# A change to a kernel

A Trainium2 kernel in raw Bass. Each change is traced through the code before it is run; then its result is given, and at the end why.

## The inputs

From the reference program:

~~~python
D_MODEL = 1024
BATCH = 1
SEQ = 1024
DEPTH = 1
DEC_BATCH = 8
DEC_SEQ = 8
PAST_LEN = 2048
PAGE_SIZE = 128
HEAD_DIM = 64
N_ATT_HEADS = 12
ATT_WIDTH = N_ATT_HEADS * HEAD_DIM
CONV_WIDTH = D_MODEL - ATT_WIDTH
MIX_WIDTH = ATT_WIDTH + CONV_WIDTH
CONV_K = 31
DILATED_BRANCHES = ((128, 1), (512, 4), (2048, 16))
MAX_WINDOW = 2048
N_BUCKETS = 32
MAX_EXACT = N_BUCKETS // 2
MAX_DISTANCE = 2048
N_MEM = 256
X_HEADS = 4
X_HEAD_DIM = D_MODEL // X_HEADS
D_FF = -(-(8 * D_MODEL) // (3 * 256)) * 256
EPS = 1e-6
ATT_SCALE = HEAD_DIM ** -0.5
X_SCALE = X_HEAD_DIM ** -0.5
kernel_name = 'hybrid_dilated_conformer_decoder_step'
_drawn_inputs = setup_inputs
def setup_inputs(seed: int = 0) -> dict:
    key = jax.random.key(seed)
    ks = jax.random.split(key, 32)
    f32 = jnp.float32
    buf_len = min(MAX_WINDOW, PAST_LEN)
    def nrm(k, shape, scale=1.0):
        return jax.random.normal(k, shape, f32) * scale
    def gain(k, shape):
        return 1.0 + 0.05 * jax.random.normal(k, shape, f32)
    return {
        'x_prompt': nrm(ks[0], (BATCH, SEQ, D_MODEL)),
        'x_sample': nrm(ks[1], (DEC_BATCH, DEC_SEQ, D_MODEL)),
        'mem_prompt': nrm(ks[2], (BATCH, N_MEM, D_MODEL)),
        'cache_win_k': nrm(ks[3], (DEPTH, DEC_BATCH, buf_len, N_ATT_HEADS, HEAD_DIM)),
        'cache_win_v': nrm(ks[4], (DEPTH, DEC_BATCH, buf_len, N_ATT_HEADS, HEAD_DIM)),
        'cache_conv': nrm(ks[5], (DEPTH, DEC_BATCH, CONV_K - 1, CONV_WIDTH), 0.5),
        'cache_mem_k': nrm(ks[6], (DEPTH, DEC_BATCH, N_MEM, X_HEADS, X_HEAD_DIM)),
        'cache_mem_v': nrm(ks[7], (DEPTH, DEC_BATCH, N_MEM, X_HEADS, X_HEAD_DIM)),
        'rpb_table': nrm(ks[8], (N_BUCKETS, N_ATT_HEADS), 0.5),
        'norm_mix_g': gain(ks[9], (DEPTH, D_MODEL)),
        'w_in': nrm(ks[10], (DEPTH, D_MODEL, 3 * ATT_WIDTH + 2 * CONV_WIDTH), D_MODEL ** -0.5),
        'conv_w': nrm(ks[11], (DEPTH, CONV_K, CONV_WIDTH), CONV_K ** -0.5),
        'conv_b': nrm(ks[12], (DEPTH, CONV_WIDTH), 0.02),
        'conv_ln_g': gain(ks[13], (DEPTH, CONV_WIDTH)),
        'conv_ln_b': nrm(ks[14], (DEPTH, CONV_WIDTH), 0.02),
        'w_out': nrm(ks[15], (DEPTH, MIX_WIDTH, D_MODEL), MIX_WIDTH ** -0.5),
        'norm_x_g': gain(ks[16], (DEPTH, D_MODEL)),
        'norm_mem_g': gain(ks[17], (DEPTH, D_MODEL)),
        'w_xq': nrm(ks[18], (DEPTH, D_MODEL, X_HEADS * X_HEAD_DIM), D_MODEL ** -0.5),
        'w_xk': nrm(ks[19], (DEPTH, D_MODEL, X_HEADS * X_HEAD_DIM), D_MODEL ** -0.5),
        'w_xv': nrm(ks[20], (DEPTH, D_MODEL, X_HEADS * X_HEAD_DIM), D_MODEL ** -0.5),
        'w_xo': nrm(ks[21], (DEPTH, X_HEADS * X_HEAD_DIM, D_MODEL), (X_HEADS * X_HEAD_DIM) ** -0.5),
        'norm_ffn_g': gain(ks[22], (DEPTH, D_MODEL)),
        'w_ffn_gate': nrm(ks[23], (DEPTH, D_MODEL, D_FF), D_MODEL ** -0.5),
        'w_ffn_up': nrm(ks[24], (DEPTH, D_MODEL, D_FF), D_MODEL ** -0.5),
        'w_ffn_down': nrm(ks[25], (DEPTH, D_FF, D_MODEL), D_FF ** -0.5),
        'norm_final_g': gain(ks[26], (D_MODEL,)),
    }
def setup_inputs(seed=0):
    import zlib
    import numpy as np
    out = dict(_drawn_inputs(seed))
    spreads = {}
    factors = {'conv_b': 4.631, 'conv_ln_g': 2.787, 'conv_ln_b': 8.0, 'norm_x_g': 8.0}
    for name, (base, spread) in spreads.items():
        noise = np.random.default_rng([zlib.crc32(name.encode()), seed]).standard_normal(out[name].shape)
        drawn = base * np.exp(spread * noise) if base else spread * noise
        out[name] = __import__('jax').numpy.asarray(drawn.astype(out[name].dtype))
    for name, factor in factors.items():
        out[name] = (out[name] * factor).astype(out[name].dtype)
    return out
~~~

## The kernel

This version passes the check below. Parts that the changes do not touch are left out, as marked.

~~~python
import math
from contextlib import ExitStack
import numpy as np
import concourse.bass as bass
from concourse import mybir
F32 = mybir.dt.float32
F32R = mybir.dt.float32r
ALU = mybir.AluOpType
ACT = mybir.ActivationFunctionType
AX = mybir.AxisListType
P = 128
D = 1024
# ... lines 13 to 50 left out
def layer_step(nc, A):
    ctx = ExitStack()
    with ctx:
# ... lines 54 to 321 left out
        xq_ready = sem("xq_ready")
        xq_done = sem("xq_done")
        xs_ready = sem("xs_ready")
        xmx_done = sem("xmx_done")
        xe_done = sem("xe_done")
        xn_done = sem("xn_done")
        xt_turned = sem("xt_turned")
        xt_done = sem("xt_done")
        xv_ready = sem("xv_ready")
        xv_hi = sem("xv_hi")
        xv_lo = sem("xv_lo")
        c_in = [sem(f"c_in{i}") for i in range(5)]
        cq_ready = sem("cq_ready")
        xf_full = [sem(f"xf_full{i}") for i in range(2)]
        xf_free = [sem(f"xf_free{i}") for i in range(2)]
        cs_ready = sem("cs_ready")
        c_act = sem("c_act")
        c_dve = sem("c_dve")
        co_hi = sem("co_hi")
        def own_head(h, src):
            return src[:, 0:2 * P].rearrange("p (c b r) -> p c b r", c=2, b=4)[:, :, :, NI * h:NI * h + NI]
        f_ready = sem("f_ready")
        f_tanh = sem("f_tanh")
        f_gate = sem("f_gate")
        f_gated = sem("f_gated")
        f_silu = sem("f_silu")
        f_whole = sem("f_whole")
        f_factor = sem("f_factor")
        f_hi = sem("f_hi")
        f_lo = sem("f_lo")
        d_ready = sem("d_ready")
        d_added = sem("d_added")
        y_scaled = sem("y_scaled")
        y_turned = [sem(f"y_turned{i}") for i in range(2)]
        y_done = [sem(f"y_done{i}") for i in range(2)]
        def proj_products(slot, rhs_hi, rhs_lo, groups, banks, chunks=KC):
            out = []
            for g, (t0, n) in enumerate(groups):
                for kc in range(chunks):
                    for m, (w, r) in enumerate(((w_hi, rhs_hi), (w_hi, rhs_lo), (w_lo, rhs_hi))):
                        out.append((g, banks[g][:, 0:n], w[slot][:, kc * P:(kc + 1) * P],
                                    r[:, kc, t0:t0 + n], kc == 0 and m == 0,
                                    kc == chunks - 1 and m == 2))
            return out
        TURNS = ((0, 3), (3, 6), (6, 9))
        FACTOR_BANKS = (bank[6], bank[7], bank[5])
        GLU = [(n, g) for g in range(3) for n in range(2)] + [(n, g) for n in range(2, 4) for g in range(3)]
        TURN_AFTER = {(0, 0): 3, (0, 2): 4, (1, 1): 5, (1, 2): 6, (2, 1): 7, (2, 2): 8}
        def glu_out(e):
            n, g = GLU[e]
            return (t_done if n % 2 else a_done), 3 * (n // 2) + g + 1
        def glu_count(e):
            return sum(g < 2 for n, g in GLU[:e + 1])
        QKV = range(FIRST_QKV, FIRST_QKV + 3 * PAIRS)
        CONV_TILES = 12
        CONV_UNITS = [(tap, c) for tap in range(TAPS) for c in range(2)]
        SUM_TILE, SQ_TILE = FIRST_QKV + 12, FIRST_QKV + 15
        def conv_units(n, g):
            at = 3 * (n - FIRST_QKV) + g
            if at >= 3 * CONV_TILES:
                return range(0)
            return range(len(CONV_UNITS) * at // (3 * CONV_TILES), len(CONV_UNITS) * (at + 1) // (3 * CONV_TILES))
        def turned_in(n):
            c, which = divmod(n - 1 - FIRST_QKV, 3)
            return (c, which) if n > FIRST_QKV and which < 2 else None
        STEPS, UNITS = 4 * PAIRS, 2 * PAIRS
        def chunks(d):
            a = d % 4
            return [(h, 0, 0, (a + 1) * P, 0, a, h) for h in range(2)] \
                + [(h, 1, (a + 1) * P, 512, 0, 7 - a, 2 + h) for h in range(2)] \
                + [(h, 2, (a + 1) * P + 512, (4 - a) * P, 512, 7 - a, h) for h in range(2)]
        def segment(d, s):
            a = d % 4
            return slice(0, (a + 1) * P) if s == 0 else slice((a + 1) * P, 9 * P)
        FILL = {}
# ... lines 397 to 418 stand in the diff
                for i in range(2, 4):
                    FILL["K1", u, i] = len(FILL)
        number("P", STEPS - 1, 5)
        number("O", STEPS - 1, 1)
        number("PS", UNITS - 1, 3)
        number("OS", UNITS - 1, 1)
        number("OT", UNITS - 1, 1)
        FILLS = [len(range(b, len(FILL), 3)) for b in range(3)]
        KEY_DMAS = (2, 2, 4)
        VALUE_DMAS = 6
        def member(u, g):
            return 2 * (u // 4) + g // 2, 2 * (u % 4) + g % 2
        def member_columns(g):
            return slice(P * (g // 2), P * (g // 2) + P)
        NEW_TILES = ((0, 4), (4, 8), (8, 11))
        XU = XH * QT
        def beside_step(v):
            n, odd = divmod(v, 2)
            parts = []
            if not odd and 1 <= n <= 8:
                parts.append(("S", n - 1, 0))
            if not odd and n in (5, 9):
                parts.append(("C", n // 9, 0))
            if n < 8:
                parts += [("K", n, 2 * odd), ("K", n, 2 * odd + 1)]
            elif 9 <= n < 17:
                parts.append(("W" if odd else "V", n - 9, 0))
            return parts
        XFILL = {}
        for v in range(XU + 2):
            for part in beside_step(v):
                if part[0] != "S":
                    XFILL[part] = len(XFILL)
        def xfill(kind, n, i=0):
            f = XFILL[kind, n, i]
            return bank[5 + f % 2], f % 2, f // 2
        def c_place(kind, n):
            return (n % 4, n // 4 + 1) if kind == "K" else ((4, 0, 1, 2)[n % 4], n // 4 + (3 if n % 4 else 1))
        block = ctx.enter_context(nc.Block())
        @block.sync
        def _(sp_):
            def hold(s, value):
                sp_.wait_ge(s, value)
                sp_.sem_inc(tick, 1)
            def load_w(n, src):
                slot, use = weight_turn(n)
                if n >= 2:
                    sp_.wait_ge(w_ready[slot], use - 1)
                sp_.dma_start(w_raw[slot][:, :].rearrange("p (k c) -> p k c", c=P), src)\
                   .then_inc(w_loaded[slot], 16)
            def w_cols(w, c0):
                return w[:, c0:c0 + P].rearrange("(k p) c -> p k c", p=P)
            x_p, x_s = A["x_prompt"], A["x_sample"]
            def load_x(t):
                if t < QT:
                    sp_.dma_start(x_nat[t], x_p[t * P:(t + 1) * P, :]).then_inc(x_in[t], 16)
                else:
                    sp_.dma_start(x_nat[t][0:TS, :], x_s).then_inc(x_in[t], 16)
            load_x(0)
            sp_.dma_start(g_mix[:, :], A["norm_mix_g"].partition_broadcast(P)).then_inc(gmix_loaded, 16)
            load_x(1)
            load_x(2)
            load_w(0, w_cols(A["w_in"], 3 * AW))
            load_w(1, w_cols(A["w_in"], 3 * AW + CW))
            for t in range(3, QT + 1):
                load_x(t)
            sp_.dma_start(table[:, :], A["rpb_table"].rearrange("b h -> h b"),
                           allow_slow_non_contiguous=True).then_inc(tab_loaded, 16)
            sp_.wait_ge(pool_step, 4)
            sp_.dma_start(vec_nat[0:TAPS, :], A["conv_w"]).then_inc(vec_loaded, 16)
            for r, name in ((32, "conv_b"), (33, "conv_ln_g"), (34, "conv_ln_b")):
                sp_.dma_start(vec_nat[r:r + 1, :], A[name]).then_inc(vec_loaded, 16)
            for r, name in ((0, "norm_x_g"), (8, "norm_ffn_g"), (16, "norm_final_g")):
                sp_.dma_start(gain_nat[r:r + KC, :], A[name]).then_inc(vec_loaded, 16)
            for g in range(2):
# ... lines 494 to 499 left out
            def load_qkv(n):
                c, which = divmod(n - FIRST_QKV, 3)
# ... lines 502 to 532 left out
            for n in range(FIRST_QKV + 3, FIRST_QKV + 3 * PAIRS):
                load_qkv(n)
                c, which = divmod(n - FIRST_QKV - 5, 3)
# ... lines 536 to 553 left out
            def cached(rows, u, b):
                p, e = divmod(u, 4)
# ... lines 556 to 578 left out
            def keys_turned(u, j):
                f = FILL[f"K{j}", u, 1 if j == 2 else 3]
# ... lines 581 to 611 left out
            for u in range(UNITS):
# ... lines 613 to 627 left out
                if u:
                    f = FILL["OS", u - 1, 0]
# ... lines 630 to 635 left out
                elif u == UNITS - 3:
# ... lines 637 to 654 left out
            f = FILL["OS", UNITS - 1, 0]
# ... lines 656 to 666 left out
            def load_c(kind, n):
                e, h = divmod(n, XH)
# ... lines 669 to 694 left out
            for n in range(8):
                if n == 0:
                    sp_.wait_ge(xs_ready, QT)
                elif n < 4:
# ... lines 699 to 746 left out
        def _(pool):
# ... lines 748 to 783 left out
            def spread_sums(d):
                if d:
                    f = FILL["P", d - 1, 4]
# ... lines 787 to 797 left out
            def split_m(i):
# ... lines 799 to 802 left out
                else:
                    f = FILL["OS", UNITS - 1, 0]
# ... lines 805 to 827 left out
        def _(pe):
# ... lines 829 to 892 left out
            for n in QKV:
# ... lines 894 to 896 left out
                for g, out, w, r, start, stop in proj_products(slot, h_hi, h_lo, GROUPS, banks):
# ... lines 898 to 900 left out
                    elif start:
# ... lines 902 to 905 left out
                    elif stop:
                        last.then_inc(w_used[slot], 1)
                    if not stop:
                        continue
                    if n == FIRST_QKV and g == 0:
                        pe.wait_ge(u_done, 6)
                        for c in range(2):
                            pe.transpose(bank[6][0:TS, c * P:(c + 1) * P], u_new[:, c, :], ident[:, :])
                            last = pe.transpose(bank[6][0:HIST, CW + c * P:CW + (c + 1) * P],
                                                u_p[:, c, TP:TP + HIST], ident[:, :])
                        last.then_inc(vec_turned, 1)
                    if turned_in(n):
                        turn_kv(*turned_in(n), g)
                    if n == SUM_TILE and g < 2:
                        if g == 0:
                            pe.wait_ge(kv_done, 2 * (n - FIRST_QKV))
                            pe.wait_ge(ln_step, 1)
                            ln_sum(y_conv, 0)
                            ln_sum(y_conv, 1)
                        else:
                            pe.wait_ge(ln_step, 3)
                            ln_sum(y_conv, 2)
                    if n == SQ_TILE and g < 2:
                        if g == 0:
                            pe.wait_ge(kv_done, 2 * (n - FIRST_QKV))
                            pe.wait_ge(ln_act, 2)
                            ln_sum(ln_sq, 0)
                            ln_sum(ln_sq, 1)
                        else:
                            pe.wait_ge(ln_act, 3)
                            ln_sum(ln_sq, 2)
            def fill(kind, at, i=0):
                f = FILL[kind, at, i]
                if f >= 3:
                    pe.wait_ge(t_free[f % 3], f // 3)
                return bank[4 + f % 3], t_full[f % 3]
            def emptied(kind, at, count):
                for i in range(max(0, count - 3), count):
                    f = FILL[kind, at, i]
                    pe.wait_ge(t_free[f % 3], f // 3 + 1)
            def turn_keys(u, j, fills):
                q = 3 * u + j
                if 0 in fills:
                    pe.wait_ge(kn_in[q % 2], 16 * sum(KEY_DMAS[p % 3] for p in range(q % 2, q + 1, 2)))
                for i in fills:
                    out, full = fill(f"K{j}", u, i)
                    for k in range(4):
                        g, t = (i, k) if j < 2 else (2 * i + k // 2, k % 2)
                        last = pe.transpose(out[:, k * P:(k + 1) * P], kb[q % 2][:, g % 2, t, member_columns(g)],
                                            ident[:, :])
                    last.then_inc(full, 1)
            def sample_scores(u, j):
                emptied(f"K{j}", u, 2 if j == 2 else 4)
                if 3 * u + j:
                    pe.wait_ge(sr_done, 3 * u + j)
                else:
                    pe.wait_ge(kv_done, 36)
                for g in range(4):
                    c, b = member(u, g)
                    keys = kt2[:, g, :] if j == 2 else kt01[:, g, :]
                    last = pe.matmul(bank[7][32 * g:32 * g + 32, 0:256 if j == 2 else 512], q_blk[:, c, b, :], keys,
                                     start=True, stop=True)
                if j == 2:
                    for g in (0, 2):
                        c, b = member(u, g)
                        last = pe.matmul(bank[7][32 * g:32 * g + 64, 256:256 + TS],
                                         q_blk[:, c, b:b + 2, :].rearrange("p b r -> p (b r)"),
                                         k_T[c][:, TP:T], start=True, stop=True)
                last.then_inc(st_ready, 1)
            def scores(d):
                c = d // 4
                for m, (h, _, _, n, key0, qb, at) in enumerate(chunks(d)):
                    if m >= 4:
                        pe.wait_ge(sc_free, 6 * d + m - 3)
                    elif d:
                        pe.wait_ge(sc_free, 6 * (d - 1) + (m + 5 if m < 2 else m + 1))
# ... lines 982 to 989 stand in the diff
                        h, at = divmod(k, 9)
                        last = pe.transpose(out[:, (k - 4 * i) * P:(k - 4 * i + 1) * P], sp[:, h, at * P:(at + 1) * P],
                                            ident[:, :])
                    if i == 4:
                        pe.wait_ge(rr_spread, 4 * d + 4)
                        for s in range(2):
                            last = pe.transpose(out[:, (2 + s) * P:(3 + s) * P], rrec[:, s, :], ident[:, :])
                    last.then_inc(full, 1)
            def values(d):
                c, a = divmod(d, 4)
                emptied("P", d, 5)
                out, full = fill("O", d)
                for s, qb in enumerate((a, 7 - a)):
                    for k in range(qb + 1):
                        for h in range(2):
                            at = 9 * h + (a + 1) * s + k
                            last = pe.matmul(out[HD * h:HD * h + HD, s * P:(s + 1) * P],
                                             v_nat[c][:, k, HD * h:HD * h + HD], p_T[:, at * P:(at + 1) * P],
                                             start=k == 0, stop=k == qb)
                last.then_inc(full, 1)
            def turn_sample_p(u, fills=range(3)):
                pe.wait_ge(sx_done, u + 1)
                for i in fills:
                    t0, t1 = NEW_TILES[i]
                    out, full = fill("PS", u, i)
                    for t in range(t0, t1):
                        n = P if t < KT else TS
                        last = pe.transpose(out[0:n, (t - t0) * P:(t - t0 + 1) * P], srow[:, t * P:t * P + n], ident[:, :])
                    last.then_inc(full, 1)
            def sample_values(u):
                emptied("PS", u, 3)
                last_unit = u == UNITS - 1
                pe.wait_ge(vn_in, 16 * VALUE_DMAS * (u + 1))
                if last_unit:
                    pe.wait_ge(vn_early_in, 16 * 2)
                out, full = fill("OS", u)
                for t in range(KT + 1):
                    for g in range(4):
                        c = member(u, g)[0]
                        place = vn_early if last_unit and t < EARLY else vn
                        keys = place[:, g % 2, t, member_columns(g)] if t < KT else vs_nat[:, c * P:(c + 1) * P]
                        last = pe.matmul(out[32 * g:32 * g + 32, 0:P], pT_s[:, t, 32 * g:32 * g + 32], keys,
                                         start=t == 0, stop=t == KT)
                last.then_inc(full, 1)
            def turn_sample_out(u):
                emptied("OS", u, 1)
                out, full = fill("OT", u)
                pe.transpose(out[:, 0:P], o_sb[:, :], ident[:, :]).then_inc(full, 1)
            pe.wait_ge(qkv_done, 9 * PAIRS)
# ... lines 1039 to 1053 stand in the diff
                    if u:
                        sample_values(u - 1)
                    sample_scores(u, 2)
                else:
                    sample_scores(u, 0)
                    turn_keys(u, 1, [0, 1])
                if d:
                    values(d - 1)
                if not second:
                    turn_keys(u, 1, [2, 3])
                if second and u:
                    turn_sample_out(u - 1)
            turn_p(STEPS - 1)
            values(STEPS - 1)
            turn_sample_p(UNITS - 1)
            sample_values(UNITS - 1)
            def turn_x_again(t):
                rows = P if t < QT else TS
                if t % 3 == 0:
                    pe.wait_ge(x_loaded[t // 3], 48)
                for j in range(2):
                    if t:
                        pe.wait_ge(xr_done[j], t)
                    for k in range(4):
                        last = pe.transpose(bank[6 + j][:, k * P:k * P + rows],
                                            x_again[t][0:rows, (4 * j + k) * P:(4 * j + k + 1) * P],
                                            ident[0:rows, 0:rows])
                    last.then_inc(xr_turned, 1)
            def turn_memory(t):
                pe.wait_ge(m_step, 6 + t)
                for j in range(2):
                    if t:
                        pe.wait_ge(m_lo_done, j + 1)
                    else:
                        pe.wait_ge(xr_done[j], QT + 1)
                    for k in range(4):
                        last = pe.transpose(bank[6 + j][:, k * P:(k + 1) * P],
                                            mn[t][:, (4 * j + k) * P:(4 * j + k + 1) * P], ident[:, :])
                    last.then_inc(m_turned, 1)
            def project_memory(j):
                slot, use = m_place("M", j)
                pe.wait_ge(w_ready[slot], use)
                if j < 2:
                    pe.wait_ge(m_lo_done, 4)
                else:
                    pe.wait_ge(m_kv_done, j - 1)
                if j == 7:
                    pe.wait_ge(n_rms, 2)
                for _, out, w, r, start, stop in proj_products(slot, m_hi, m_lo, ((0, NM),),
                                                               [bank[6 + j % 2]]):
                    last = pe.matmul(out, w, r, start=start, stop=stop)
                last.then_inc(w_used[slot], 1)
            def turn_mem(j):
                pe.wait_ge(m_read, j + 1)
                src = m_v[j // 2 % 2] if j % 2 else mk_T[:, j // 2, :]
                for t in range(2):
                    last = pe.transpose(bank[6 + j % 2][:, t * P:(t + 1) * P],
                                        src[:, t * P:(t + 1) * P], ident[:, :])
                last.then_inc(m_kv_turned, 1)
            def project(kind, j, ready, free, beside_it):
                slot, use = m_place(kind, j)
                pe.wait_ge(w_ready[slot], use)
                for g in range(3):
                    free(g)
                    products = proj_products(slot, g_hi, g_lo, GROUPS[g:g + 1], residual_banks[j % 2][g:g + 1])
                    for third in range(3):
                        for _, out, w, r, start, stop in products[8 * third:8 * third + 8]:
                            last = pe.matmul(out, w, r, start=start, stop=stop)
                        if third == 2:
                            last.then_inc(*((ready, 1) if g < 2 else (w_used[slot], 1)))
                        beside_it(g, third)
            def project_stream(n0, turns, step, rhs, banks, groups, free, ready, free_per, base=0):
                prods = [proj_products(s, *rhs, groups, banks[s]) for s in range(2)]
                ng = len(groups)
                with pe.Fori(0, turns) as i:
# ... lines 1129 to 1159 left out
            def project_out(j):
                def free(g):
                    if j == 0:
                        pe.wait_ge(cv_lo, KC * (g + 1))
                    elif j == 1:
# ... lines 1165 to 1181 left out
            def project_q(j):
                def free(g):
                    if j == 0:
                        pe.wait_ge(n_lo, KC * (g + 1))
                    elif j == 1:
# ... lines 1187 to 1199 left out
            for kind, j in M_TILES:
                if kind == "O":
                    project_out(j)
                elif kind == "M":
# ... lines 1204 to 1262 left out
            for v in range(XU + 3):
                if v < XU:
                    h, qb = divmod(v, QT)
# ... lines 1266 to 1293 left out
                for kind, n, i in beside_step(v):
                    if kind == "K":
                        turn_c_keys(n, i)
                    elif kind == "S":
                        c_scores(n)
                    elif kind == "C":
                        turn_c_p(n)
                    elif kind == "V":
# ... lines 1302 to 1326 left out
            def first_gate_up(n):
                for g in range(3):
                    pe.wait_ge(fn_lo, KC * (g + 1))
                    for k in range(2):
# ... lines 1331 to 1340 left out
                        elif (g, k) == (1, 1):
# ... lines 1342 to 1367 left out
            def turn_y(t, j):
# ... lines 1369 to 1371 left out
                elif j == 1 and t >= 3:
# ... lines 1373 to 1385 left out
                if t + 4 <= QT:
                    turn_y(t + 4, 0)
        @block.scalar
        def _(act):
            act.wait_ge(pool_step, 5)
            act.activation(first_root[:, :], eps[:, :], ACT.Sqrt)
            for t in range(QT + 1):
                rows, at = (P if t < QT else TS), slice(t, t + 1)
                act.wait_ge(x_in[t], 16)
                act.activation(squares_of_x[0:rows, :], x_nat[t][0:rows, :], ACT.Square,
                               accum_out=ssq[0:rows, at]).then_inc(x_rms, 1)
                act.wait_ge(x_rms, 2 * t + 1)
                act.activation(rms[0:rows, at], ssq[0:rows, at], ACT.Sqrt, bias=eps[0:rows, 0:1],
                               scale=1.0 / D).then_inc(x_rms, 1)
                for tt in ([t - 1] if t else []) + ([t] if t == QT else []):
                    n = P if tt < QT else TS
                    for j in range(2):
                        act.wait_ge(x_turned, 2 * tt + j + 1)
                        src = bank[4 + 2 * (tt % 2) + j][:, :].rearrange("p (k n) -> p k n", k=4)[:, :, 0:n]
                        act.activation(h_hi[:, 4 * j:4 * j + 4, tt * P:tt * P + n], src, ACT.Copy)\
                           .then_inc(hi_done, 1)
            for e, (n, g) in enumerate(GLU):
                slot, use = weight_turn(n)
                t0, w = GROUPS[g]
                if g < 2:
                    act.wait_ge(glu_ready, glu_count(e))
                else:
                    act.wait_ge(w_used[slot], use)
                if n >= 2:
                    act.wait_ge(u_done, g + 1)
                if n % 2 == 0:
                    act.activation(a_half[:, t0:t0 + w], bank[e % 4][:, 0:w], ACT.Copy, scale=0.5).then_inc(a_done, 1)
                else:
                    act.activation(tanh_g[:, t0:t0 + w], bank[e % 4][:, 0:w], ACT.Tanh, scale=0.5).then_inc(t_done, 1)
            act.wait_ge(vec_turned, 3)
            act.activation(us_nat[:, :], bank[6][0:TS, 0:CW], ACT.Copy).then_inc(un_done, 1)
            act.activation(up_nat[:, :], bank[6][0:HIST, CW:2 * CW], ACT.Copy).then_inc(un_done, 1)
            def read_kv(c, which, j):
                r = 6 * c + 3 * which + j
                src, (t0, t1) = bank[6 + r % 2], TURNS[j]
                act.wait_ge(kv_turned, r + 1)
                if r == 3:
                    act.wait_ge(s1a_over, 1)
                if not which and c and j == 0:
                    act.wait_ge(k_out, 16 * c)
                dst, new = (v_nat[c], vs_nat) if which else (k_nat, ks_nat)
                full = min(t1, QT)
                last = act.activation(dst[:, t0:full, :], src[:, 0:P * (full - t0)].rearrange("p (t c) -> p t c", c=P),
                                      ACT.Copy)
                if t1 > QT:
                    last = act.activation(new[0:TS, c * P:(c + 1) * P], src[0:TS, P * 2:P * 3], ACT.Copy)
                last.then_inc(kv_done, 1)
            def swish_half(c):
                for g, (t0, n) in enumerate(GROUPS):
                    act.wait_ge(ln_step, 10 + 3 * c + g + 1)
                    act.activation(ln_sq[:, c, t0:t0 + n], y_conv[:, c, t0:t0 + n], ACT.Identity,
                                   bias=half_vec[:, c, 1:2], scale=half_vec[:, c, 0:1]).then_inc(ln_act, 1)
                    act.wait_ge(ln_act, 5 + 2 * (3 * c + g) + 1)
                    act.activation(ln_th[c][:, t0:t0 + n], ln_sq[:, c, t0:t0 + n], ACT.Tanh).then_inc(ln_act, 1)
            for n in QKV:
                if n == SUM_TILE + 1:
                    for c in range(2):
                        act.wait_ge(ln_step, 6 + c)
                        act.activation(ln_sq[:, c, :], y_conv[:, c, :], ACT.Square).then_inc(ln_act, 1)
                if n == SQ_TILE:
                    for g, (t0, w) in enumerate(GROUPS):
                        act.wait_ge(ln_sums, 3 + g + 1)
                        act.activation(ln_sd[:, t0:t0 + w], bank[6 + g % 2][:, 0:w], ACT.Sqrt, bias=eps[:, 0:1],
                                       scale=1.0 / CW).then_inc(ln_act, 1)
                if turned_in(n):
                    for j in range(3):
                        read_kv(*turned_in(n), j)
                        if n == SQ_TILE + 1 and j < 2:
                            swish_half(j)
            def filled(kind, at, i=0):
                f = FILL[kind, at, i]
                act.wait_ge(t_full[f % 3], f // 3 + 1)
                return bank[4 + f % 3], t_free[f % 3]
            def turned_p(d):
                for i in range(5):
                    src, free = filled("P", d, i)
                    if i == 4 and d:
                        f = FILL["O", d - 1, 0]
                        act.wait_ge(t_free[f % 3], f // 3 + 1)
                    act.activation(p_T[:, 4 * i * P:4 * i * P + 512], src[:, :], ACT.Copy).then_inc(free, 1)
            def turned_last_keys(u):
                if u:
                    act.wait_ge(st_ready, 3 * u)
                for i in range(2):
                    src, free = filled("K2", u, i)
                    act.activation(kt2[:, 2 * i:2 * i + 2, :].rearrange("p b n -> p (b n)"), src[:, :], ACT.Copy)\
                        .then_inc(free, 1)
            def softmax(d):
                for e in range(4):
                    h, s = e % 2, e // 2
                    act.wait_ge(nm_ready, 4 * d + e + 1)
                    act.activation(sp[:, h, segment(d, s)], sp[:, h, segment(d, s)], ACT.Exp, bias=nmax[:, h, s:s + 1],
                                   accum_out=rsum[:, h, s:s + 1]).then_inc(ex_done, 1)
            def sample_softmax(u):
                act.wait_ge(snm_done, 2 * u + 2)
                act.activation(srow[:, :], srow[:, :], ACT.Exp, bias=snm[:, 0:1], accum_out=srs[:, 0:1])\
                   .then_inc(sx_done, 1)
            def turned_sample_p(u):
                for i, (t0, t1) in enumerate(NEW_TILES):
                    src, free = filled("PS", u, i)
                    full = min(t1, KT)
                    last = act.activation(pT_s[:, t0:full, :], src[:, 0:(full - t0) * P]
                                          .rearrange("p (t n) -> p t n", n=P), ACT.Copy)
                    if t1 > KT:
                        last = act.activation(pT_s[0:TS, KT, :], src[0:TS, (KT - t0) * P:(KT - t0 + 1) * P], ACT.Copy)
                    last.then_inc(free, 1)
            for d in range(STEPS):
                u, second = divmod(d, 2)
                if u and not second:
                    sample_softmax(u - 1)
                if d:
                    turned_p(d - 1)
                if second:
                    turned_last_keys(u)
                elif u:
                    turned_sample_p(u - 1)
                softmax(d)
            turned_p(STEPS - 1)
            sample_softmax(UNITS - 1)
            turned_sample_p(UNITS - 1)
            def attended_hi(g):
                t0, n = GROUPS[g]
                for k in range(KC):
                    act.activation(g_hi[:, k, t0:t0 + n], xT[:, k, t0:t0 + n], ACT.Copy).then_inc(cv_hi, 1)
            act.wait_ge(ln_step, 22)
            act.wait_ge(v_out, 96)
            f = FILL["O", STEPS - 1, 0]
            act.wait_ge(t_free[f % 3], f // 3 + 1)
            attended_hi(0)
            attended_hi(1)
            f = FILL["OT", UNITS - 1, 0]
            act.wait_ge(t_free[f % 3], f // 3 + 1)
            attended_hi(2)
            for t in range(QT + 1):
                n = P if t < QT else TS
                if t in (0, 2, 5):
                    act.wait_ge(cv_lo, KC * (1 + (0, 2, 5).index(t)))
                act.wait_ge(xr_turned, 2 * t + 1)
                act.activation(xT[:, 0:4, t * P:t * P + n],
                               bank[6][:, :].rearrange("p (k n) -> p k n", k=4)[:, :, 0:n],
                               ACT.Copy).then_inc(xr_done[0], 1)
            act.wait_ge(m_in, 48)
            for t in range(2):
                if t:
                    act.wait_ge(m_step, 2 * t)
                act.activation(tools_x["sq"][0][:, 0:D], mn[t], ACT.Square, accum_out=m_ssq[:, t:t + 1]).then_inc(m_step, 1)
                act.wait_ge(m_step, 2 * t + 1)
                act.activation(m_rms[:, t:t + 1], m_ssq[:, t:t + 1], ACT.Sqrt, bias=eps[:, 0:1], scale=1.0 / D)\
                   .then_inc(m_step, 1)
            def square(tools, turn, i, s):
                act.wait_ge(r_added, 6 * i + (30 * turn + 6 + 3 * s + 3))
                act.sem_inc(tick, 1)
                act.activation(tools["sq"][s][:, :], xT[:, 2 * i + s, :], ACT.Square).then_inc(r_squared, 1)
            def squares(tools, turn):
                with act.Fori(0, KC // 2) as i:
                    for s in range(2):
                        square(tools, turn, i, s)
            def root(tools, turn):
                act.wait_ge(n_sum, turn + 1)
                for a, z, n in ((0, QT, P), (QT, QT + 1, TS)):
                    act.activation(tools["rms"][0:n, a:z], bank[7][0:n, a:z], ACT.Sqrt, bias=eps[0:n, 0:1],
                                   scale=1.0 / D).then_inc(n_rms, 1)
            act.wait_ge(m_step, 4)
            def memory_hi(t):
                for j in range(2):
                    act.wait_ge(m_turned, 2 * t + j + 1)
                    act.activation(m_hi[:, 4 * j:4 * j + 4, t * P:(t + 1) * P],
                                   bank[6 + j][:, :].rearrange("p (k n) -> p k n", k=4), ACT.Copy).then_inc(m_hi_done, 1)
            def read_memory(j):
                slot, use = m_place("M", j)
                act.wait_ge(w_used[slot], use)
                src = bank[6 + j % 2][:, 0:NM]
                act.activation(m_v[j // 2 % 2][:, :] if j % 2 else mk_T[:, j // 2, :], src, ACT.Copy)\
                   .then_inc(m_read, 1)
            for kind, j in M_TILES[:M_TILES.index(("O", KC - 1))]:
                if (kind, j) == ("O", 2):
                    memory_hi(0)
                    memory_hi(1)
                if kind == "O":
                    square(tools_x, 0, j // 2, j % 2)
                else:
                    read_memory(j)
            for g, (t0, n) in enumerate(GROUPS):
                if g == 2:
                    for m in turned_beside(("Q", 0)):
                        read_memory(m)
                act.wait_ge(r_added, 3 * KC + 3 + g + 1)
                for k in range(KC):
                    act.activation(g_hi[:, k, t0:t0 + n], xT[:, k, t0:t0 + n], ACT.Copy,
                                   scale=gains[:, k:k + 1]).then_inc(n_hi, 1)
            square(tools_x, 0, KC // 2 - 1, 1)
            root(tools_x, 0)
# ... lines 1583 to 1602 left out
            def c_out_hi(n):
                e, h = divmod(n, XH)
# ... lines 1605 to 1609 left out
            for v in range(XU + 4):
# ... lines 1611 to 1628 left out
                for kind, n, i in beside_step(v):
                    if kind == "K" and i % 2 == 0:
                        read_c_keys(n, i)
                    elif kind == "S" and n % XH == XH - 1:
                        c_exp(n // XH)
                    elif kind == "C":
                        read_c_p(n)
                    elif kind == "W":
# ... lines 1637 to 1697 left out
        def _(dve):
# ... lines 1699 to 1773 left out
            def read_qkv(n, g):
                c, which = divmod(n - FIRST_QKV, 3)
# ... lines 1776 to 1786 left out
                elif which == 0:
# ... lines 1788 to 1790 left out
                elif g < 2:
# ... lines 1792 to 1838 left out
            for n in QKV:
                for g in range(3):
# ... lines 1841 to 1848 left out
                    if n == SUM_TILE:
# ... lines 1850 to 1852 left out
                        elif g == 1:
                            centre(2)
                    if n == SQ_TILE:
# ... lines 1856 to 1858 left out
                        elif g == 2:
# ... lines 1860 to 1863 left out
                    elif n == SQ_TILE + 1:
# ... lines 1865 to 1868 left out
            def filled(kind, at, i=0):
                f = FILL[kind, at, i]
# ... lines 1871 to 1884 left out
            def turned_keys(u, j, fills):
                for i in fills:
                    src, free = filled(f"K{j}", u, i)
                    dve.tensor_copy(kt01[:, i, :], src[:, :]).then_inc(free, 1)
            def bias_scores(d):
                if d % 4 == 0:
                    dve.wait_ge(strip_loaded, 32 * (d // 4 + 1))
                for m, (h, s, at, n, key0, qb, of) in enumerate(chunks(d)):
# ... lines 1893 to 1900 left out
                    elif m >= 4:
# ... lines 1902 to 1934 left out
            def read_values(d):
                c, a = divmod(d, 4)
# ... lines 1937 to 1945 left out
            def read_sample(u):
                p, e = divmod(u, 4)
# ... lines 1948 to 1955 left out
            for d in range(STEPS):
                u, second = divmod(d, 2)
                if not second:
                    turned_keys(u, 0, range(4))
                if u and not second:
                    inverse_sample_sum(u - 1)
                bias_scores(d)
                bias_sample(u, 1 if second else 0)
                if second:
# ... lines 1965 to 1975 left out
                if not second:
                    turned_keys(u, 1, [2, 3])
                if second and u:
# ... lines 1979 to 2137 left out
            def c_out_lo(n):
                e, h = divmod(n, XH)
# ... lines 2140 to 2150 left out
            for v in range(XU + 5):
# ... lines 2152 to 2166 left out
                for kind, n, i in beside_step(v):
                    if kind == "K" and i % 2:
                        read_c_keys(n, i)
                    elif kind == "S" and n % XH == XH - 1:
                        c_max(n // XH)
                    elif kind == "C":
                        c_inverse(n)
                    elif kind == "V":
                        read_c_values(n)
                    elif kind == "W":
# ... lines 2177 to 2207 left out
            def gate(n, i=None):
                base, first_ch = (0, 0) if i is None else (4, 2)
                at = lambda v, per: v if i is None else per * i + v
                for ch in range(2):
                    for k in range(2):
                        slot, use = weight_turn(n + 2 * ch + k, i, 6)
                        for g, (t0, w) in enumerate(GROUPS):
# ... lines 2215 to 2217 left out
                            elif g < 2:
# ... lines 2219 to 2254 left out
            def add_down(n, i=None):
                for r in range(24):
                    k, rr = divmod(r, 12)
# ... lines 2258 to 2264 left out
                    o, g = divmod(r, 3)
# ... lines 2266 to 2333 left out
~~~

## The check

Each version is built for the chip and then run in the instruction-level simulator with its race detector on. The run must end, and the outputs must be finite and agree with the reference within bounds. A version can fail by a data race, a semaphore race, a deadlock, NaN or inf, wrong values, a read of memory that it has not written, or a refusal by the build. The simulator fills memory that was never written with NaN and refuses most reads of bytes that still belong to an earlier tile.

## Change 1, to the kernel above

~~~diff
--- before.py
+++ after.py
@@ -397,22 +397,28 @@
         def number(kind, at, count):
             for i in range(count):
                 FILL[kind, at, i] = len(FILL)
+        def first_fills(d):
+            u, second = divmod(d, 2)
+            if not d:
+                return [("K0", 0, i) for i in range(4)]
+            p = [("P", d - 1, i) for i in range(5)]
+            if second:
+                k = [("K2", u, i) for i in range(2)]
+                return p[0:2] + k[0:1] + p[2:4] + k[1:2] + p[4:5]
+            k = [("K0", u, i) for i in range(4)]
+            s = [("PS", u - 1, i) for i in range(3)]
+            return [p[0], k[0], p[1], k[1], p[2], p[3], k[2], p[4], s[0], k[3], s[1], s[2]]
         for d in range(STEPS):
             u, second = divmod(d, 2)
-            if d:
-                number("P", d - 1, 5)
+            for kind, at, i in first_fills(d):
+                FILL[kind, at, i] = len(FILL)
             if second:
-                number("K2", u, 2)
                 if u:
                     number("OS", u - 1, 1)
                 number("O", d - 1, 1)
                 if u:
                     number("OT", u - 1, 1)
             else:
-                for i in range(4):
-                    FILL["K0", u, i] = len(FILL)
-                    if u and i < 3:
-                        FILL["PS", u - 1, i] = len(FILL)
                 number("K1", u, 2)
                 if d:
                     number("O", d - 1, 1)
@@ -982,8 +988,8 @@
                     half = slice(HD * h, HD * h + HD)
                     pe.matmul(bank[at][:, 0:n], q_T[c][half, qb * P:(qb + 1) * P], k_T[c][half, key0:key0 + n],
                               start=True, stop=True).then_inc(sc_ready, 1)
-            def turn_p(d):
-                for i in range(5):
+            def turn_p(d, fills=range(5)):
+                for i in fills:
                     pe.wait_ge(ex_done, 4 * d + (3 if i < 2 else 4))
                     out, full = fill("P", d, i)
                     for k in range(4 * i, min(18, 4 * i + 4)):
@@ -1039,15 +1045,13 @@
             pe.wait_ge(kv_done, 6 * PAIRS)
             for d in range(STEPS):
                 u, second = divmod(d, 2)
-                if d:
-                    turn_p(d - 1)
-                if second:
-                    turn_keys(u, 2, [0, 1])
-                else:
-                    for i in range(4):
-                        turn_keys(u, 0, [i])
-                        if u and i < 3:
-                            turn_sample_p(u - 1, [i])
+                for kind, at, i in first_fills(d):
+                    if kind == "P":
+                        turn_p(at, [i])
+                    elif kind == "PS":
+                        turn_sample_p(at, [i])
+                    else:
+                        turn_keys(at, int(kind[1]), [i])
                 scores(d)
                 if second:
                     sample_scores(u, 1)
~~~

### Trace

1. Hunks in order.
   - Hunk 1 adds `first_fills(d)` and numbers `FILL` from it. This changes which f, hence which `bank[4 + f % 3]`, `t_full[f % 3]` and `t_free[f % 3]`, the kinds P, K2, K0 and PS get. O, OS, OT and K1 keep their place after them.
   - Hunk 2 gives `turn_p` a `fills` argument. Its waits on `ex_done` and `rr_spread` stay inside the loop.
   - Hunk 3 replaces the head of each PE step by a loop over `first_fills(d)`, calling `turn_p`, `turn_sample_p` or `turn_keys` one fill at a time.
   - The scalar, vector, pool and sync code is not in the diff.

2. Does PE issue order match the numbering? Both iterate `first_fills(d)`, and `number` keeps order for the rest. At d = 0 the list is K0 0..3, so f = 0..3. Then `number("K1", u, 2)` gives 4 and 5, and `if d` skips O. K1 fills 2 and 3 follow, as 6 and 7. A few lines near 415 sit between the hunk's end and the loop `for i in range(2, 4)`, but the PE loop at d = 0 issues only `scores(0)`, `sample_scores(0, 0)`, `turn_keys(0, 1, [0, 1])` and `turn_keys(0, 1, [2, 3])` after its K0 fills. So eight fills, 0 to 7, come before step 1. Numbering and issue agree.

3. Are the key waits kept when fills are issued singly? `if 0 in fills: pe.wait_ge(kn_in[q % 2], ...)` fires for `[0]`, and fill 0 always precedes fill 1, 2 and 3 of its kind. The later fills run behind it on the same queue, so the wait covers them. `turn_p` for i = 2 waits `ex_done` 4d + 4, for i < 2 only 4d + 3, and i = 4 still waits `rr_spread`. `turn_sample_p(at, [i])` waits `sx_done` each time, as before.

4. Even steps, with d = 2 (u = 1) as the trip. PE order is P0, K0_0, P1, K0_1, P2, P3, K0_2, P4, PS0, K0_3, PS1, PS2.
   - Scalar reads P0..P4 in `turned_p(1)`, then PS0..PS2 in `turned_sample_p(0)`. That is the same relative order as PE's.
   - Vector reads K0_0..K0_3 in `turned_keys(u, 0, range(4))`, first thing in its step. That also is PE's relative order.
   - Could PE stall on a fill whose reader waits for a later one? Position 4 (P2) needs position 1 (K0_0), which vector frees. Position 7 (P4) needs position 4 (P2), which scalar frees. Position 9 (K0_3) needs position 6 (K0_2), vector. Position 11 (PS2) needs position 8 (PS0), scalar after P4 at position 7. Every fill needed has its reader's earlier fills before it in PE order.
   - `sx_done` for PS comes from `sample_softmax(u - 1)`, which scalar issues before `turned_p`. The even list taken alone has no cycle in the printed lines.

5. Odd steps, with d = 1 (u = 0), the first. `p[0:2] + k[0:1] + p[2:4] + k[1:2] + p[4:5]` gives
   - P0 f = 8 (bank 6), P1 f = 9 (bank 4), K2_0 f = 10 (bank 5), P2 f = 11 (bank 6), P3 f = 12 (bank 4), K2_1 f = 13 (bank 5), P4 f = 14 (bank 6).

   Who reads these? The P fills are read by scalar in `turned_p(d - 1)`. The K2 fills are read by scalar too, in `turned_last_keys(u)`: `src, free = filled("K2", u, i)`, then the copy to `kt2` with `.then_inc(free, 1)`. So one queue reads all seven.

6. In which order does scalar read them? The printed loop has
   - `if d: turned_p(d - 1)`
   - `if second: turned_last_keys(u)`

   So it reads P0, P1, P2, P3, P4, then K2_0, K2_1. PE's order puts K2_0 and K2_1 before P4. Is three banks of slack enough to absorb that?

7. Walk through the waits.
   - PE P0: `t_free[2] >= 2`, fills 2 and 5 freed by vector. PE P1: `t_free[0] >= 3`, fills 0, 3 and 6. PE K2_0: `t_free[1] >= 3`, fills 1, 4 and 7. All are K0 and K1 fills that vector copies; they pass.
   - Scalar reads P0 and P1, giving `t_free[2] = 3` and `t_free[0] = 4`. It then waits `t_full[2] >= 4` for P2.
   - PE P2, f = 11: `t_free[2] >= 3` holds, and `ex_done` 4 comes from `softmax(0)`, already issued. PE P3, f = 12: `t_free[0] >= 4` holds. Scalar reads both.
   - PE K2_1, f = 13: `fill` issues `pe.wait_ge(t_free[1], 4)`. Increments of `t_free[1]` so far are for fills 1, 4 and 7, so the value is 3. The fourth belongs to f = 10, which is K2_0.
   - Scalar is now in `turned_p(0)` at i = 4: `act.wait_ge(t_full[2], 5)`, with f = 14. `t_full[2]` has counted fills 2, 5, 8 and 11, so it is 4. The fifth is the last transpose of P4.

8. Does any line break this? PE issues P4 only after K2_1, and its queue is held at the wait. Scalar frees K2_0 only after P4, and its queue is FIFO. Could vector raise `t_free[1]`? Its readers are `turned_keys` for K0 and K1 plus O, OS and OT. Each waits for its own fill's `t_full`, and the next vector fill is O(0) at f = 15, behind P4 on PE. The key DMA does not matter, since even with `kn_in` met the hold remains. Scalar's extra `if i == 4 and d` wait is skipped for argument 0. The cycle is closed: PE waits for scalar to free bank 5, and scalar waits for PE to fill bank 6.

9. Why did the previous order not hang here? P0..P4 came first, then K2_0, K2_1, matching scalar's order exactly.

10. Remaining places.
    - `keys_turned` on sync and `spread_sums` on pool look up `FILL` by key, so they follow the new numbers; their bodies are partly left out. K0's last fill is still 3 and K2's is still 1.
    - `emptied("K2", u, 2)` and `emptied("P", d, 5)` also use keys. `emptied("P", ...)` checks only the last three P fills; the earlier two are read before them on the same scalar queue.
    - No new operand, dtype or bank appears.

11. Ranking: the cycle at d = 1 depends on no timing. It uses fixed counts and in-order queues, and it is met before any later step could give wrong data. Nothing before it races in the printed lines. The forecast is a run that stops in step 1, with PE held on `t_free[1] >= 4` and scalar on `t_full[2] >= 5`.

Verdict before the run: it deadlocks (chance of passing: 2 in 100).

### Result

The version deadlocked.

~~~text
DeadlockException: Deadlock detected!
simulate(): machine quiescent with 37 timeline(s) still parked — deadlock:
  core 0 I-10771: parked on SemWait { wait: SyncWait { sync_type: semaphore, id: 170, ant_name: Some("t_full2"), wait_mode: sem_ge_imm, wait_value: Some(5), wait_reg: None }, receive_overhead_ns: 8 }
  core 0 I-12681: parked on SemWait { wait: SyncWait { sync_type: semaphore, id: 162, ant_name: Some("sc_ready"), wait_mode: sem_ge_imm, wait_value: Some(7), wait_reg: None }, receive_overhead_ns: 7 }
[cut]
~~~

## Trying a fix

Steps 5 to 8 found it. The message's `t_full2` wait for 5 is scalar's for P4, f = 14, in `turned_p(0)`; PE is held before P4 by K2_1's `t_free[1]` wait. Scalar has to read K2_0 and K2_1 where `first_fills(d)` puts them. The message is cut after `sc_ready`.

~~~diff
--- before.py
+++ after.py
@@ -1466,6 +1466,6 @@
                 act.wait_ge(t_full[f % 3], f // 3 + 1)
                 return bank[4 + f % 3], t_free[f % 3]
-            def turned_p(d):
-                for i in range(5):
+            def turned_p(d, fills=range(5)):
+                for i in fills:
                     src, free = filled("P", d, i)
                     if i == 4 and d:
@@ -1473,8 +1473,8 @@
                         act.wait_ge(t_free[f % 3], f // 3 + 1)
                     act.activation(p_T[:, 4 * i * P:4 * i * P + 512], src[:, :], ACT.Copy).then_inc(free, 1)
-            def turned_last_keys(u):
-                if u:
+            def turned_last_keys(u, fills=range(2)):
+                if u and 0 in fills:
                     act.wait_ge(st_ready, 3 * u)
-                for i in range(2):
+                for i in fills:
                     src, free = filled("K2", u, i)
                     act.activation(kt2[:, 2 * i:2 * i + 2, :].rearrange("p b n -> p (b n)"), src[:, :], ACT.Copy)\
@@ -1503,9 +1503,12 @@
                 if u and not second:
                     sample_softmax(u - 1)
-                if d:
+                if second:
+                    for kind, at, i in first_fills(d):
+                        if kind == "P":
+                            turned_p(at, [i])
+                        else:
+                            turned_last_keys(at, [i])
+                elif d:
                     turned_p(d - 1)
-                if second:
-                    turned_last_keys(u)
-                elif u:
                     turned_sample_p(u - 1)
                 softmax(d)
~~~

On odd steps scalar now reads all seven fills in PE's order, so K2_0 is freed before P4 is needed. The `st_ready` wait for 3u counts scores issued two steps earlier and cannot close a new cycle. Fill counts and bank use stay the same. Even steps already match per reader. The remaining risk is a left-out sync or pool wait that relied on P4 preceding the key fills; that is unlikely, so a pass is expected. Chance of passing: 88 in 100.

The patched version passed the check.

The run confirms that scalar reading the seven odd-step fills in PE's order removes the cycle, and that no second fault stood behind it in the check; the patched version was not run on a chip. The patch cures the fault and keeps both lists of `first_fills`. Scalar's reads of P2 to P4 stand behind K2_0, hence behind its key DMA, but change 1 had already put them there by PE's order. The try asks for more than is needed where it says that scalar has to read both K2 fills at their places in `first_fills(d)`. Only K2_0 must be read before scalar waits for P4: K2_1, f = 13, may be read after P4, f = 14, because P4 needs only f = 11 freed. The printed code shows no other place to mend.

## Why change 1 failed

The rule comes from the code: a queue that reads several kinds must take their fills in the order in which PE issues them, unless the ring's slack of three banks covers the difference. Before the change PE issued all P fills before the K2 fills, which was scalar's own order.

A chip would hang as well (not run there): the skill pages make ScalarE strict FIFO, and PE reorders only weight loads.

The trace in hindsight. Steps 5 to 8 decided it, and their counts hold. Step 2 is wrong that a few lines sit between the first hunk's end and the loop `for i in range(2, 4)`: the hunk's old side covers lines 397 to 418, and the loop follows directly. Its fill numbers 0 to 7 hold. Step 4, on the even steps, was never reached by the failing run. The patched version keeps that list unchanged and passed, so its order is now borne out in the simulator, although parts of the vector, sync and pool code it leans on are left out. Step 8's list of vector readers rests partly on omitted bodies, but the stall in the message agrees with it. Step 10's `emptied` lookups for K2 and P stood behind the held fill on PE; the patched version ran past them and passed. Step 9's account of the old order holds from the printed code.

To carry over. When fills of a shared bank ring are reissued in a new order, list each reader queue's own order beside it and compute the free and full counts at the first step where they differ. A reader that takes two interleaved kinds one whole kind at a time can close a cycle once a later fill reuses the bank of one it has not yet read.
